# A change to a kernel

A Trainium2 kernel in Tile for eight cores. Each change is traced through the code before it is run; then its result is given, and at the end why.

## The inputs

From the reference program:

~~~python
D_MODEL = 2048
BATCH = 1
SEQ = 256
DEPTH = 1
MIX_WIDTH = D_MODEL
CONV_WIDTH = MIX_WIDTH // 2
CONV_GROUPS = 8
CONV_K = 3
ATTN_WIDTH = MIX_WIDTH - CONV_WIDTH
N_DIFF_HEADS = 8
DIFF_DK = ATTN_WIDTH // N_DIFF_HEADS // 2
DIFF_DV = 2 * DIFF_DK
FFN_DIM = 5632
Q_BLOCK = 128
EPS = 1e-6
IN_COLS = 3 * CONV_WIDTH + 3 * ATTN_WIDTH
kernel_name = "hybrid_conv_diffattn_macaron_block"
_drawn_inputs = setup_float32
def setup_float32(seed: int = 0) -> dict:
    key = jax.random.key(0)
    ks = jax.random.split(key, 20)
    f32 = jnp.float32
    def w(k, shape, fan_in):
        return jax.random.normal(k, shape, f32) * fan_in ** -0.5
    def gain(k, shape):
        return 1.0 + 0.05 * jax.random.normal(k, shape, f32)
    return {
        "x": jax.random.normal(ks[0], (BATCH, SEQ, D_MODEL), f32),
        "ffn1_norm": gain(ks[1], (DEPTH, D_MODEL)),
        "ffn1_w_gate": w(ks[2], (DEPTH, D_MODEL, FFN_DIM), D_MODEL),
        "ffn1_w_up": w(ks[3], (DEPTH, D_MODEL, FFN_DIM), D_MODEL),
        "ffn1_w_down": w(ks[4], (DEPTH, FFN_DIM, D_MODEL), FFN_DIM),
        "mix_norm": gain(ks[5], (DEPTH, D_MODEL)),
        "w_in": w(ks[6], (DEPTH, D_MODEL, IN_COLS), D_MODEL),
        "conv_w": w(ks[7], (DEPTH, CONV_K, CONV_WIDTH), CONV_K),
        "lambda_q1": 0.1 * jax.random.normal(ks[8], (DEPTH, DIFF_DK), f32),
        "lambda_k1": 0.1 * jax.random.normal(ks[9], (DEPTH, DIFF_DK), f32),
        "lambda_q2": 0.1 * jax.random.normal(ks[10], (DEPTH, DIFF_DK), f32),
        "lambda_k2": 0.1 * jax.random.normal(ks[11], (DEPTH, DIFF_DK), f32),
        "subln_w": gain(ks[12], (DEPTH, DIFF_DV)),
        "w_out": w(ks[13], (DEPTH, MIX_WIDTH, D_MODEL), MIX_WIDTH),
        "ffn2_norm": gain(ks[14], (DEPTH, D_MODEL)),
        "ffn2_w_gate": w(ks[15], (DEPTH, D_MODEL, FFN_DIM), D_MODEL),
        "ffn2_w_up": w(ks[16], (DEPTH, D_MODEL, FFN_DIM), D_MODEL),
        "ffn2_w_down": w(ks[17], (DEPTH, FFN_DIM, D_MODEL), FFN_DIM),
        "final_norm": gain(ks[18], (D_MODEL,)),
    }
def setup_float32(seed=0):
    import zlib
    import numpy as np
    out = dict(_drawn_inputs(seed))
    spreads = {}
    factors = {'lambda_k1': 8.0, 'lambda_q2': 8.0, 'subln_w': 2.925, 'ffn2_norm': 3.661}
    for name, (base, spread) in spreads.items():
        noise = np.random.default_rng([zlib.crc32(name.encode()), seed]).standard_normal(out[name].shape)
        drawn = base * np.exp(spread * noise) if base else spread * noise
        out[name] = __import__('jax').numpy.asarray(drawn.astype(out[name].dtype))
    for name, factor in factors.items():
        out[name] = (out[name] * factor).astype(out[name].dtype)
    return out
def setup_inputs():
    return {k: jnp.asarray(v).astype(jnp.bfloat16) for k, v in setup_float32(0).items()}
~~~

## The kernel

This version passes the check below.

~~~python
import ml_dtypes
import numpy as np
from concourse import mybir
import concourse.bass as bass
ALL = [list(range(8))]
A8 = ("core_a", "core_b", "hbm")
F32 = mybir.dt.float32
BF = mybir.dt.bfloat16
I32 = mybir.dt.int32
ACTF = mybir.ActivationFunctionType
ALU = mybir.AluOpType
AX = mybir.AxisListType
ENG = mybir.EngineType
EPS = 1e-6
D = 2048
NK = 16
FF = 704
def input_shard_spec():
    return {
        "ffn1_w_gate": (None, None, A8),
        "ffn1_w_up": (None, None, A8),
        "ffn1_w_down": (None, A8, None),
        "w_in": (None, None, "core_a"),
        "w_out": (None, None, A8),
        "ffn2_w_gate": (None, None, A8),
        "ffn2_w_up": (None, None, A8),
        "ffn2_w_down": (None, None, A8),
    }
def _const_tables():
    t = np.zeros((128, 272), np.float32)
    t[:, 0:128] = np.eye(128)
    for p in range(128):
        t[p, 128 + p % 16] = 1.0
    q = np.arange(128)[:, None]
    k = np.arange(128)[None, :]
    t[:, 144:272] = np.where(k <= q, 0.0, -1e30)
    m = np.zeros((8, 128, 2), np.float32)
    m[:4, :, 0] = 1.0
    m[4:, :, 1] = 1.0
    return t.astype(ml_dtypes.bfloat16), m
class Event:
    def __init__(self):
        self.time = None
class Emitter:
    def __init__(self):
        self.t = 0.0
        self.c = 0.0
        self.eng = {}
        self.procs = []
        self.n = 0
    def spawn(self, gen, prio, at=None):
        self.n += 1
        self.procs.append([prio, self.n, self.t if at is None else at, gen])
    def prio(self, v):
        self.cur[0] = v
    def left(self, more=0.0):
        return max(0.0, self.c + more - self.t)
    def run(self):
        while self.procs:
            def wake(p):
                if isinstance(p[2], Event):
                    return None if p[2].time is None else p[2].time
                return p[2]
            known = [(wake(p), p) for p in self.procs if wake(p) is not None]
            ready = [p for w, p in known if w <= self.t + 1e-9]
            if not ready:
                self.t = min(w for w, _ in known)
                continue
            p = min(ready, key=lambda p: (p[0], p[1]))
            self.c = self.t
            self.cur = p
            try:
                v = next(p[3])
            except StopIteration:
                self.procs.remove(p)
                continue
            p[2] = v if isinstance(v, Event) else self.t + v
class Timed:
    def __init__(self, em, eng, key, fixed, per):
        self.em, self.engine, self.key, self.fixed, self.per = em, eng, key, fixed, per
        em.eng[key] = 0.0
    def __getattr__(self, name):
        f = getattr(self.engine, name)
        def call(*a, **kw):
            r = f(*a, **kw)
            o = a[0] if a else kw["out"]
            if name == "tensor_reduce":
                o = a[1]
            n = 1
            for d in list(o.shape)[1:]:
                n *= int(d)
            em = self.em
            end = max(em.c + 0.12, em.eng[self.key]) + self.fixed + n * self.per
            em.eng[self.key] = em.c = end
            return r
        return call
HOP = 2.35
def kernel(tc, ins, outs):
    nc = tc.nc
    out = outs[0]
    em = Emitter()
    V = Timed(em, nc.vector, "V", 0.065, 1 / 960)
    S = Timed(em, nc.scalar, "S", 0.1, 1 / 1220)
    G, T = nc.gpsimd, nc.tensor
    tab_np, msk_np = _const_tables()
    tab_d = nc.inline_tensor(tab_np, name="ctab")
    msk_d = nc.inline_tensor(msk_np, name="cmsk")
    pid_s = nc.sync.partition_id()
    pid_g = nc.gpsimd.partition_id()
    def sync_after(later, earlier):
        tc.add_manual_dep(later.ins, earlier.ins.name,
                          mybir.DependencyInfo(mybir.DependencyClass.Sync, mybir.DependencyReason.DATA),
                          reason="dma pacing")
    with (
        tc.sbuf_pool(name="wp", bufs=1) as wp,
        tc.sbuf_pool(name="cp", bufs=1) as cp,
        tc.sbuf_pool(name="ap", bufs=1) as ap,
        tc.sbuf_pool(name="sp", bufs=2) as sp,
        tc.psum_pool(name="pp", bufs=3) as pp,
        tc.manual_schedule(engines={ENG.PE, ENG.Activation, ENG.DVE, ENG.Pool, ENG.SP}),
    ):
        def bank(h, name):
            print("PRED", name, round(em.t, 2))
            return pp.tile([128, 512], F32, tag=f"g{h}", name=name)
        def bank_bf(h, name):
            return pp.tile([128, 1024], BF, tag=f"g{h}", name=name)
        def obank(name):
            print("PRED", name, round(em.t, 2))
            return pp.tile([128, 512], F32, tag="o", name=name, bufs=2)
        def mm(o, lhsT, rhs, n, start, stop):
            T.matmul(o, lhsT=lhsT, rhs=rhs, start=start, stop=stop, skip_group_check=True)
            em.t += max(n, 50) / 1950.0
            em.c = em.t + 0.05
        def tr(o, in_, idn):
            T.transpose(o, in_, idn)
            em.t += 128 / 1950.0
            em.c = em.t + 0.05
        def hop():
            return em.left(HOP + (0.9 if clock[0] > em.c else 0.0))
        def until(t):
            return max(0.0, t - em.t)
        warm = cp.tile([128, 512], BF, name="warm")
        nc.vector.memset(warm[:], 0.0)
        tab = cp.tile([128, 272], BF, name="tab")
        vec1 = cp.tile([16, 128], BF, name="vec1")
        nc.scalar.dma_start(out=tab[:], in_=tab_d[:, :])
        nc.scalar.dma_start(out=vec1[:], in_=ins["ffn1_norm"][0].rearrange("(a b) -> a b", b=128))
        nc.scalar.preload_act_table(ACTF.Exp)
        ident = tab[:, 0:128]
        sel1 = tab[:, 128:144]
        cmask = tab[:, 144:272]
        big = [ap.tile([128, 6144], BF, name=f"big{h}") for h in range(2)]
        x_sb = [cp.tile([128, D], BF, name=f"x{h}") for h in range(2)]
        rcv = [big[h][:, 2048:4096] for h in range(2)]
        yag = [big[h][:, 2048:4096].rearrange("p (r f) -> p r f", r=8) for h in range(2)]
        hag1 = [big[h][:, 4096:6144].rearrange("p (r f) -> p r f", r=8) for h in range(2)]
        aag = [big[h][:].rearrange("p (r f) -> p r f", r=8) for h in range(2)]
        fin_t = [ap.tile([128, 8, 129], F32, name=f"fin{h}") for h in range(2)]
        hag2 = [fin_t[h][:, :, 0:128].bitcast(BF) for h in range(2)]
        xin = ins["x"]
        for c in range(2):
            nc.sync.dma_start(out=x_sb[0][:, 1024 * c:1024 * c + 1024], in_=xin[0, 0:128, 1024 * c:1024 * c + 1024])
        pace = []
        arrive = {}
        clock = [1.6]
        def wload(out_ap, in_ap, nbytes, key=None, depth=3):
            d = nc.sync.dma_start(out=out_ap, in_=in_ap)
            if len(pace) >= depth + 6:
                sync_after(d, pace[-depth])
            pace.append(d)
            clock[0] += nbytes / 330e3
            if key is not None:
                arrive[key] = clock[0] + 1.0
            return d
        def load_gu(f, first=False):
            wg = ins[f + "_w_gate"][0].rearrange("(k p) c -> p k c", p=128)
            wu = ins[f + "_w_up"][0].rearrange("(k p) c -> p k c", p=128)
            tiles = []
            for i in range(8):
                w = wp.tile([128, 2, 2, FF], BF, tag=f"gu{i}", name=f"gu{i}_{f}")
                wload(w[:, :, 0, :], wg[:, 2 * i:2 * i + 2, :], 128 * 2 * FF * 2)
                wload(w[:, :, 1, :], wu[:, 2 * i:2 * i + 2, :], 128 * 2 * FF * 2, (f, "gu", i))
                tiles.append(w)
                if i == 0 and first:
                    nc.sync.dma_start(out=x_sb[1][:], in_=xin[0, 128:256, :])
                    clock[0] += 1.6
            return tiles
        clock[0] += 1.6
        gu1 = load_gu("ffn1", True)
        vecs = cp.tile([128, 128], BF, name="vecs")
        nc.vector.memset(vecs[:], 0.0)
        nc.gpsimd.dma_start(out=vecs[0:16, :], in_=ins["mix_norm"][0].rearrange("(a b) -> a b", b=128))
        nc.gpsimd.dma_start(out=vecs[16:18, :],
                            in_=ins["ffn2_norm"][0, bass.ds(pid_g * 256, 256)].rearrange("(i b) -> i b", b=128))
        nc.gpsimd.dma_start(out=vecs[18:19, :], in_=ins["subln_w"][:, :])
        for k in range(3):
            nc.gpsimd.dma_start(out=vecs[20 + 2 * k:22 + 2 * k, :],
                                in_=ins["conv_w"][0, k, bass.ds((pid_g % 4) * 256, 256)].rearrange("(i b) -> i b", b=128))
        selown = cp.tile([128, 16], BF, name="selown")
        nc.gpsimd.dma_start(out=selown[:], in_=tab_d[:, bass.ds(pid_g * 16, 16)])
        msk = cp.tile([128, 2], F32, name="msk")
        nc.gpsimd.dma_start(out=msk[:], in_=msk_d[bass.ds(pid_g, 1), :, :].rearrange("a p c -> (a p) c"))
        lamv = cp.tile([128, 4, 64], BF, name="lamv")
        for i, n in enumerate(["lambda_q1", "lambda_k1", "lambda_q2", "lambda_k2"]):
            nc.gpsimd.dma_start(out=lamv[:, i, :], in_=ins[n][:, :].to_broadcast([128, 64]))
        gfin = cp.tile([128, 256], BF, name="gfin")
        nc.gpsimd.dma_start(out=gfin[:],
                            in_=ins["final_norm"][bass.ds(pid_g * 256, 256)].unsqueeze(0).to_broadcast([128, 256]))
        wd1_t = wp.tile([128, 6, D], BF, tag="wd", name="wd1")
        wdv = ins["ffn1_w_down"][0]
        for k in range(6):
            n = 128 if k < 5 else 64
            wload(wd1_t[0:n, k, :], wdv[128 * k:128 * k + n, :], n * D * 2, ("wd1", k))
        win = wp.tile([128, 4, 4, 3, 256], BF, name="win")
        wi_v = ins["w_in"][0].rearrange("(kk k p) (j c) -> kk p k j c", p=128, k=4, j=3)
        off = nc.sync.snap((pid_s % 4) * 256)
        for j in range(3):
            for kk in range(4):
                wload(win[:, kk, :, j, :], wi_v[kk, :, :, j, bass.ds(off, 256)], 128 * 4 * 256 * 2, ("win", j))
        wo = wp.tile([128, 16, 256], BF, name="wo")
        wov = ins["w_out"][0].rearrange("(k p) c -> p k c", p=128)
        for i in range(2):
            wload(wo[:, 8 * i:8 * i + 8, :], wov[:, 8 * i:8 * i + 8, :], 128 * D * 2, ("wo", i))
        late = {}
        def load_wd2():
            w = wp.tile([128, 8, 6, 256], BF, tag="wd", name="wd2")
            v = ins["ffn2_w_down"][0]
            for r in range(8):
                wload(w[:, r, 0:5, :], v[r * FF:r * FF + 640, :].rearrange("(c p) n -> p c n", p=128), 128 * 5 * 512)
            wload(w[0:64, :, 5, :], v.rearrange("(r q) n -> q r n", q=FF)[640:704, :, :], 64 * 8 * 512, ("wd2", 0))
            return w
        ones_f = cp.tile([128, 128], F32, name="ones_f")
        nc.vector.memset(ones_f[:], 1.0)
        g1T = cp.tile([128, 16], F32, name="g1T")
        epsD = cp.tile([128, 1], F32, name="epsD")
        nc.vector.memset(epsD[:], EPS)
        gT = cp.tile([128, 32], F32, name="gT")
        sel25 = cp.tile([128, 16], BF, name="sel25")
        qz = [ap.tile([128, 2, 2, 128], BF, name=f"qz{h}") for h in range(2)]
        aT1 = [ap.tile([128, 6, 128], BF, tag=f"aT{h}", name=f"aT_{h}") for h in range(2)]
        for h in range(2):
            G.memset(qz[h][:], 0.0)
            G.memset(aT1[h][64:128, 5, :], 0.0)
        kT = ap.tile([128, 2, 256], BF, name="kT")
        u = ap.tile([128, 2, 258], BF, name="u")
        G.memset(u[:], 0.0)
        v_sb = [ap.tile([128, 2, 128], BF, name=f"v{h}") for h in range(2)]
        rB = {(n, h): ap.tile([128, 128], F32, name=f"rB_{n}{h}") for n in ("x", "f1", "mx") for h in range(2)}
        rc = {(n, h): ap.tile([128, 1], F32, name=f"rc_{n}{h}") for n in ("x", "mx") for h in range(2)}
        ssr = [ap.tile([8, 128], F32, name=f"ssr{h}") for h in range(2)]
        x2 = [ap.tile([128, 2, 128], F32, name=f"x2_{h}") for h in range(2)]
        xtok = [ap.tile([128, 256], F32, name=f"xtok{h}") for h in range(2)]
        xres = [ap.tile([128, 8, 2, 16], F32, name=f"xres{h}") for h in range(2)]
        def warmup(n):
            wb = obank("warm_ps")
            for i in range(n):
                T.matmul(wb[:, 0:256], lhsT=warm[:, 0:128], rhs=warm[:, 0:256], start=True, stop=True, skip_group_check=True)
        warmup(12)
        def load_g1():
            ps = bank_bf(1, "ps_vec1")
            T.transpose(ps[:, 0:16], vec1[:], ident[0:16, 0:16])
            V.tensor_copy(g1T[:], ps[:, 0:16])
        def rsqrt(dst, src, n, p, w, nm):
            xs = sp.tile([128, 16], F32, tag="nr_x", name=f"nrx_{nm}")[0:p, 0:w]
            t = sp.tile([128, 16], F32, tag="nr_t", name=f"nrt_{nm}")[0:p, 0:w]
            V.tensor_scalar(xs, src, 1.0 / n, EPS, op0=ALU.mult, op1=ALU.add)
            yield em.left()
            V.tensor_scalar(dst.bitcast(I32), xs.bitcast(I32), -0.5, float(0x5F3759DF), op0=ALU.mult, op1=ALU.add)
            yield em.left()
            for _ in range(2):
                V.tensor_tensor(t, dst, dst, op=ALU.mult)
                yield em.left()
                V.scalar_tensor_tensor(t, t, -0.5, xs, op0=ALU.mult, op1=ALU.mult)
                yield em.left()
                V.scalar_tensor_tensor(dst, t, 1.5, dst, op0=ALU.add, op1=ALU.mult)
                yield em.left()
        gmix = cp.tile([128, NK, 16], F32, name="gmix")
        lr = cp.tile([128, 8], F32, name="lr")
        nlam = cp.tile([128, 1], F32, name="nlam")
        subl = cp.tile([128, 1], F32, name="subl")
        cdiag = cp.tile([128, 3, 2, 128], BF, name="cdiag")
        identf = cp.tile([128, 128], F32, name="identf")
        def late_consts():
            ps = pp.tile([128, 1024], BF, tag="o", name="ps_vec", bufs=2)
            T.transpose(ps[:, 0:128], vecs[:], ident)
            V.tensor_copy(gT[:], ps[:, 0:32])
            V.tensor_copy(gmix[:], gT[:, 0:16].unsqueeze(2).to_broadcast([128, NK, 16]))
            lp = sp.tile([128, 2, 64], F32, name="lp", bufs=1)
            V.tensor_tensor(lp[:, 0, :], lamv[:, 0, :], lamv[:, 1, :], op=ALU.mult)
            V.tensor_tensor(lp[:, 1, :], lamv[:, 2, :], lamv[:, 3, :], op=ALU.mult)
            V.tensor_reduce(lr[:, 0:2], lp[:], axis=AX.X, op=ALU.add)
            S.activation(lr[:, 2:4], lr[:, 0:2], ACTF.Exp)
            V.tensor_scalar(nlam[:], lr[:, 3:4], lr[:, 2:3], -0.2, op0=ALU.subtract, op1=ALU.add)
            V.tensor_scalar(subl[:], gT[:, 18:19], msk[:, 1:2], 0.8, op0=ALU.mult, op1=ALU.mult)
            for k in range(3):
                for i in range(2):
                    V.tensor_scalar(cdiag[:, k, i, :], ident, gT[:, 20 + 2 * k + i:21 + 2 * k + i], msk[:, 0:1],
                                    op0=ALU.mult, op1=ALU.mult)
            V.tensor_copy(identf[:], ident)
            V.tensor_scalar(sel25[:], sel1, 0.25, None, op0=ALU.mult)
        rbev = {(n, h): Event() for n in ("x", "f1", "mx", "tok") for h in range(2)}
        def spread(n, h):
            dg = sp.tile([128, 128], F32, tag="dgf", name=f"dgf_{n}{h}")
            V.tensor_scalar(dg[:], ident, rc[(n, h)][:, 0:1], None, op0=ALU.mult)
            yield em.left()
            b = obank(f"sp_{n}{h}")
            mm(b[:, 0:128], ones_f[:], dg[:], 512, True, True)
            V.tensor_copy(rB[(n, h)][:], b[:, 0:128])
            rbev[(n, h)].time = em.c
        hT1 = {}
        ht_ready = {}
        def first_norm(h):
            x = x_sb[h]
            hT = sp.tile([128, NK, 128], BF, tag="part", bufs=3, name=f"hT1_{h}")
            hT1[h] = hT
            ss = sp.tile([128, 8], F32, tag="ss", name=f"ss{h}")
            for q4 in range(4):
                ps = bank_bf(h, f"psx{h}{q4}")
                for c in range(4):
                    c2 = q4 * 4 + c
                    tr(ps[:, c * 128:c * 128 + 128], x[:, c2 * 128:c2 * 128 + 128], ident)
                if h == 0 and q4 == 0:
                    load_g1()
                V.tensor_tensor(hT[:, 4 * q4:4 * q4 + 4, :], ps[:, 0:512].rearrange("p (c t) -> p c t", c=4),
                                g1T[:, 4 * q4:4 * q4 + 4].unsqueeze(2).to_broadcast([128, 4, 128]), op=ALU.mult)
                ht_ready[(h, q4)] = em.c
                em.c = em.t
                j1 = sp.tile([128, 256], F32, tag="sq", name=f"j1{h}{q4}")
                S.activation(j1[:].bitcast(BF), x[:, 512 * q4:512 * q4 + 512], ACTF.Square, accum_out=ss[:, q4:q4 + 1])
                yield 0
            def stats():
                V.tensor_reduce(ss[:, 4:5], ss[:, 0:4], axis=AX.X, op=ALU.add)
                yield from rsqrt(rc[("x", h)][:], ss[:, 4:5], D, 128, 1, f"x{h}")
                yield from spread("x", h)
            em.spawn(stats(), 0, at=em.t + 3.0)
        def swiglu_evac(*a):
            ev = Event()
            em.spawn(swiglu_gen(ev, *a), 0, at=em.c)
            return ev
        def swiglu_gen(ev, g, u_, r, dst, p, w, nm):
            yield rbev[r]
            r = rB[r]
            rb = r[0:p, :] if w == 128 else r[0:p, :].unsqueeze(1).to_broadcast([p, w // 128, 128])
            def v3(a):
                return a if w == 128 else a.rearrange("p (c t) -> p c t", t=128)
            tm = sp.tile([128, w], F32, tag=f"tm{w}", name=f"tm_{nm}", bufs=3)[0:p, :]
            th = sp.tile([128, w], F32, tag=f"th{w}", name=f"th_{nm}", bufs=3)[0:p, :]
            V.tensor_tensor(v3(tm), v3(g), rb, op=ALU.mult)
            S.activation(th, tm, ACTF.Tanh, scale=0.5)
            yield em.left()
            V.scalar_tensor_tensor(tm, th, 1.0, tm, op0=ALU.add, op1=ALU.mult)
            V.tensor_tensor(dst, v3(tm), v3(u_), op=ALU.mult)
            ev.time = em.c
        def gate_up1(h):
            w, aT, f = gu1, aT1[h], "ffn1"
            while (h, 3) not in ht_ready:
                yield 0.05
            t = hT1[h]
            r_ = ("x", h)
            b0, b1, b2 = bank(h, f"g_f1{h}"), bank(h, f"u_f1{h}"), bank(h, f"t_f1{h}")
            b3 = obank(f"v_f1{h}")
            for k in range(NK):
                ta = max(arrive[(f, "gu", k // 2)], ht_ready[(h, k // 4)] + 0.1)
                if ta > em.t:
                    yield ta - em.t
                wk, r = w[k // 2][:, k % 2, :, :], t[:, k, :]
                for m in range(10):
                    if m < 8:
                        gu_, i = m // 4, m % 4
                        o, l = (b0, b1)[gu_][:, i * 128:i * 128 + 128], wk[:, gu_, i * 128:i * 128 + 128]
                    else:
                        i = m - 8
                        o, l = b2[:, i * 128:i * 128 + 128], wk[:, i, 512:640]
                    mm(o, l, r, 128, k == 0 and m in (0, 4, 8), k == NK - 1)
                    if m in (3, 7, 9):
                        yield 0
            evs = [swiglu_evac(b0[:, 256 * g:256 * g + 256], b1[:, 256 * g:256 * g + 256], r_, aT[:, 2 * g:2 * g + 2, :],
                               128, 256, f"a{g}_f1{h}") for g in range(2)]
            evs.append(swiglu_evac(b2[:, 0:128], b2[:, 128:256], r_, aT[:, 4, :], 128, 128, f"b_f1{h}"))
            for k in range(NK):
                wk, r = w[k // 2][:, k % 2, :, :], t[:, k, :]
                for i in range(2):
                    mm(b3[64 * i:64 * i + 64, 0:128], wk[:, i, 640:704], r, 64, k == 0, k == NK - 1)
            evs.append(swiglu_evac(b3[0:64, 0:128], b3[64:128, 0:128], r_, aT[0:64, 5, :], 64, 128, f"c_f1{h}"))
            for e in evs:
                yield e
        def after(evs, f, *a):
            for e in evs if isinstance(evs, tuple) else (evs,):
                yield e
            f(*a)
        def gate_up2(h, send):
            w, aT, f = late["gu"], aT1[h], "ffn2"
            t = hag2[h]
            r_ = ("mx", h)
            for g in range(2):
                b = bank(h, f"gu{g}_f2{h}")
                for k in range(NK):
                    ta = arrive[(f, "gu", k // 2)]
                    if ta > em.t:
                        yield ta - em.t
                    wk, r = w[k // 2][:, k % 2, :, :], t[:, k // 2, (k % 2) * 128:(k % 2) * 128 + 128]
                    for gu_ in range(2):
                        for i in range(2):
                            c = 2 * g + i
                            mm(b[:, gu_ * 256 + i * 128:gu_ * 256 + i * 128 + 128], wk[:, gu_, c * 128:c * 128 + 128], r,
                               128, k == 0 and gu_ == 0 and i == 0, k == NK - 1)
                    yield 0
                ev = swiglu_evac(b[:, 0:256], b[:, 256:512], r_, aT[:, 2 * g:2 * g + 2, :], 128, 256, f"g{g}_f2{h}")
            em.spawn(after(ev, send, 0), 0)
            b = bank(h, f"gu2_f2{h}")
            for k in range(NK):
                wk, r = w[k // 2][:, k % 2, :, :], t[:, k // 2, (k % 2) * 128:(k % 2) * 128 + 128]
                for i in range(2):
                    mm(b[:, i * 128:i * 128 + 128], wk[:, i, 512:640], r, 128, k == 0 and i == 0, k == NK - 1)
                if k % 2:
                    yield 0
            ev1 = swiglu_evac(b[:, 0:128], b[:, 128:256], r_, aT[:, 4, :], 128, 128, f"b_f2{h}")
            b3 = bank(h, f"gu3_f2{h}")
            for k in range(NK):
                wk, r = w[k // 2][:, k % 2, :, :], t[:, k // 2, (k % 2) * 128:(k % 2) * 128 + 128]
                for i in range(2):
                    mm(b3[64 * i:64 * i + 64, 0:128], wk[:, i, 640:704], r, 64, k == 0, k == NK - 1)
            ev2 = swiglu_evac(b3[0:64, 0:128], b3[64:128, 0:128], r_, aT[0:64, 5, :], 64, 128, f"c_f2{h}")
            em.spawn(after((ev1, ev2), send, 1), 0)
            yield 0
        def down1(h, part):
            aT = aT1[h]
            r_ = rc[("x", h)][:, 0:1]
            def one(b, n, k):
                p = 64 if k == 5 else 128
                mm(b[:], aT[0:p, k, :], wd1_t[0:p, k, n * 512:n * 512 + 512], 512, k == 0, k == 5)
            def evac(b, n):
                sl = slice(n * 512, n * 512 + 512)
                if n == 3:
                    S.activation(part[:, 1536:1792], b[:, 0:256], ACTF.Copy, scale=r_)
                    V.tensor_scalar(part[:, 1792:2048], b[:, 256:512], r_, None, op0=ALU.mult)
                elif n == 1:
                    V.tensor_scalar(part[:, sl], b[:], r_, None, op0=ALU.mult)
                else:
                    S.activation(part[:, sl], b[:], ACTF.Copy, scale=r_)
            if h == 0:
                bs = [bank(h, f"o{n}_f1{h}") for n in range(2)] + [obank(f"o{n}_f1{h}") for n in range(2, 4)]
                for k in range(4):
                    ta = arrive[("wd1", k)]
                    if ta > em.t:
                        yield ta - em.t
                    for n in range(4):
                        one(bs[n], n, k)
                        yield 0
                ta = arrive[("wd1", 5)]
                if ta > em.t:
                    yield ta - em.t
                for n in range(4):
                    one(bs[n], n, 4)
                    one(bs[n], n, 5)
                    evac(bs[n], n)
                    late[("p_ready", h)] = em.c
                    yield 0
            else:
                for n in range(4):
                    b = obank(f"o{n}_f1{h}")
                    for k in range(6):
                        one(b, n, k)
                        if k % 2 == 1 and k < 5:
                            yield 0
                    evac(b, n)
                    late[("p_ready", h)] = em.c
                    yield 0
        with tc.collective(
            replica_groups=ALL,
            shared_outs=[t[:] for t in big + fin_t + ssr + xres] + [rB[("f1", h)][:] for h in range(2)],
            sems=20,
        ) as cc:
            sems = list(cc.sems)
            def xchg(dst, src, **kw):
                s1 = sems.pop()
                inc = cc.remote_dma_broadcast_einops(dst, src, remote_sem=s1, **kw)
                cc.wait_inc(s1, inc, acquire=[dst])
            def f1_exchange(h):
                nm = f"f1{h}"
                part = late[("part", h)]
                r = rcv[h]
                xchg(r, part[:], rearrange="R (S t) f -> S (R t) f")
                b = bank(h, f"red_{nm}")
                xs = x_sb[h]
                for c in range(NK):
                    mm(b[:, c * 16:c * 16 + 16], xs[:, c * 128:c * 128 + 128], selown[:], 16, c == 0, False)
                em.c = late[("p_ready", h)]
                yield hop()
                for c in range(NK):
                    mm(b[:, c * 16:c * 16 + 16], r[:, c * 128:c * 128 + 128], sel25[:], 16, False, c == NK - 1)
                hh = sp.tile([128, 256], BF, tag="hh", name=f"hh_{nm}")
                V.tensor_tensor(hh[:], b[:, 0:256], gmix[:].rearrange("p c t -> p (c t)"), op=ALU.mult)
                xchg(hag1[h], hh[:], repeat="R p f -> S p R f")
                c0 = em.c
                y = sp.tile([128, 256], F32, tag="y1", name=f"y_{nm}")
                V.tensor_copy(y[:], b[:, 0:256])
                sq = sp.tile([128, 256], F32, tag="sq", name=f"sq_{nm}")
                S.activation(sq[:], b[:, 0:256], ACTF.Square)
                rd = sp.tile([128, 16], F32, tag="rd", name=f"rd_{nm}")
                V.tensor_reduce(rd[:], sq[:].rearrange("p (c t) -> p t c", t=16), axis=AX.X, op=ALU.add)
                def stats():
                    yield 0
                    b2 = obank(f"st_{nm}")
                    mm(b2[:, 0:16], ones_f[:], rd[:], 100, True, True)
                    se = sp.tile([128, 16], F32, tag="se", name=f"se_{nm}")
                    yield from rsqrt(se[:], b2[:, 0:16], D, 128, 16, nm)
                    xchg(rB[("f1", h)][:].rearrange("p (r t) -> p r t", r=8), se[:], repeat="R p f -> S p R f")
                    xchg(xres[h][:].rearrange("p r i t -> p r (i t)"), y[:].rearrange("p (s f) -> p s f", s=8),
                         rearrange="R p S f -> S p R f")
                    rbev[("f1", h)].time = em.c + 1.4
                em.spawn(stats(), 0, at=em.c)
                em.c = c0
                yield hop()
            def attn_head(h, i, fin, ob, vr):
                q = qz[h]
                nk = 128 * (h + 1)
                sb = bank(h, f"sc{h}{i}")
                for c2 in range(2):
                    o = sb[:, c2 * 256:c2 * 256 + nk]
                    mm(o, q[:, i, c2, :], kT[:, i, 0:nk], nk, c2 == 0, False)
                    mm(sb[:, c2 * 256 + nk - 128:c2 * 256 + nk], ident, cmask, 128, False, c2 == 1)
                mx = sp.tile([128, 8], F32, tag=f"mx{i}", name=f"mx{h}{i}")
                pr_ = sp.tile([128, 2, 256], BF, tag=f"pr{i}", name=f"pr{h}{i}", bufs=1)
                dg = sp.tile([128, 2, 128], BF, tag=f"dg{i}", name=f"dg{h}{i}", bufs=1)
                V.tensor_reduce(mx[:, 0:2], sb[:].rearrange("p (c k) -> p c k", c=2)[:, :, 0:nk], axis=AX.X, op=ALU.max,
                                negate=True)
                for c2 in range(2):
                    S.activation(pr_[:, c2, 0:nk], sb[:, c2 * 256:c2 * 256 + nk], ACTF.Exp,
                                 bias=mx[:, c2:1 + c2], accum_out=mx[:, 4 + c2:5 + c2])
                V.reciprocal(mx[:, 6:8], mx[:, 4:6])
                V.tensor_scalar(dg[:, 0, :], ident, mx[:, 6:7], None, op0=ALU.mult)
                V.tensor_scalar(dg[:, 1, :], ident, mx[:, 7:8], nlam[:, 0:1], op0=ALU.mult, op1=ALU.mult)
                yield em.left()
                ab = bank(h, f"ab{h}{i}")
                for kb in range(h + 1):
                    for c2 in range(2):
                        mm(ab[:, kb * 128:kb * 128 + 128], pr_[:, c2, kb * 128:kb * 128 + 128], dg[:, c2, :], 128,
                           kb == 0 and c2 == 0, c2 == 1)
                aTb = sp.tile([128, 2, 128], BF, tag=f"aTb{i}", name=f"aTb{h}{i}", bufs=1)
                V.tensor_copy(aTb[:, 0:h + 1, :], ab[:, 0:nk].rearrange("p (b t) -> p b t", t=128))
                yield em.left()
                if vr.time is None or vr.time > em.t:
                    yield vr
                if not ob:
                    ob.append(obank(f"ob{h}"))
                for kb in range(h + 1):
                    mm(ob[0][:, i * 128:i * 128 + 128], aTb[:, kb, :], v_sb[kb][:, i, :], 128, len(ob) == 1 and kb == 0, kb == h)
                ob.append(None)
                fin.time = em.t
            def mixer(h):
                t = hag1[h]
                q = qz[h]
                r_ = rB[("f1", h)]
                pb = [bank(h, f"pj{i}{h}") for i in range(3)]
                P0 = sp.tile([128, 2, 128], F32, tag="P0", name=f"P0_{h}")
                vT = sp.tile([128, 2, 128], BF, tag="vT", name=f"vT_{h}")
                ob = []
                tk = slice(h * 128, h * 128 + 128)
                vr = Event()
                fins = [Event(), Event()]
                def tile_mm(j, i, o, st):
                    ta = arrive[("win", j)]
                    if ta > em.t:
                        yield ta - em.t
                    for k in range(NK):
                        mm(o, win[:, k // 4, k % 4, j, i * 128:i * 128 + 128], t[:, :, k * 16:k * 16 + 16], 128,
                           st and k == 0, k == NK - 1)
                        if k % 4 == 3:
                            yield 0
                for i in range(2):
                    for j in range(2):
                        yield from tile_mm(j, i, pb[i][:, j * 128:j * 128 + 128], j == 0)
                    src = pb[i][:, 0:128]
                    yield rbev[("f1", h)]
                    for c2 in range(2):
                        pr = slice(64 * c2, 64 * c2 + 64)
                        V.scalar_tensor_tensor(q[pr, i, c2, :], src[pr, :], 0.125, r_[pr, :], op0=ALU.mult, op1=ALU.mult)
                    V.tensor_tensor(kT[:, i, tk], pb[i][:, 128:256], r_[:], op=ALU.mult)
                    em.spawn(attn_head(h, i, fins[i], ob, vr), 1 + h, at=em.c)
                    V.tensor_tensor(P0[:, i, :], src, r_[:], op=ALU.mult)
                for i in range(2):
                    yield from tile_mm(2, i, pb[2][:, i * 128:i * 128 + 128], i == 0)
                V.tensor_tensor(vT[:], pb[2][:, 0:256].rearrange("p (i t) -> p i t", i=2),
                                r_[:].unsqueeze(1).to_broadcast([128, 2, 128]), op=ALU.mult)
                yield em.left()
                pv = bank_bf(h, f"pv{h}")
                for i in range(2):
                    tr(pv[:, i * 128:i * 128 + 128], vT[:, i, :], ident)
                S.copy(v_sb[h][:], pv[:, 0:256].rearrange("p (i t) -> p i t", i=2))
                V.tensor_tensor(u[:, :, 2 + h * 128:130 + h * 128], kT[:, :, tk], vT[:], op=ALU.mult)
                vr.time = em.c
                yield em.left()
                bc = bank(h, f"cv{h}")
                for i in range(2):
                    for k in range(3):
                        mm(bc[:, i * 128:i * 128 + 128], cdiag[:, k, i, :],
                           u[:, i, h * 128 + k:h * 128 + k + 128], 128, i == 0 and k == 0, k == 2)
                yc = sp.tile([128, 256], F32, tag="yc", name=f"yc_{h}")
                V.tensor_tensor(yc[:], P0[:].rearrange("p i t -> p (i t)"), bc[:, 0:256], op=ALU.mult)
                for i in range(2):
                    yield fins[i]
                os_ = sp.tile([128, 256], BF, tag="os", name=f"os{h}")
                jq = sp.tile([128, 256], F32, tag="sq", name=f"jq{h}")
                st = sp.tile([128, 8], F32, tag="st", name=f"st{h}")
                ob = ob[0]
                for i in range(2):
                    S.activation(jq[:, i * 128:i * 128 + 128], ob[:, i * 128:i * 128 + 128], ACTF.Square,
                                 accum_out=st[:, i:i + 1])
                c0 = em.c
                S.copy(os_[:], ob[:, 0:256])
                em.c = c0
                yield from rsqrt(st[:, 4:6], st[:, 0:2], 128, 128, 2, f"at{h}")
                dr = sp.tile([128, 2, 128], BF, tag="dr", name=f"dr{h}")
                for i in range(2):
                    V.tensor_scalar(dr[:, i, :], ident, st[:, 4 + i:5 + i], None, op0=ALU.mult)
                yield em.left()
                bt = bank(h, f"bt{h}")
                for i in range(2):
                    mm(bt[:, i * 128:i * 128 + 128], os_[:, i * 128:i * 128 + 128], dr[:, i, :], 128, i == 0, True)
                yT = sp.tile([128, 256], BF, tag="yT", name=f"yT{h}")
                V.scalar_tensor_tensor(yT[:], bt[:, 0:256], subl[:, 0:1], yc[:], op0=ALU.mult, op1=ALU.add)
                xchg(yag[h], yT[:], repeat="R p f -> S p R f")
                yield hop()
                bx = bank(h, f"wo{h}")
                for k in range(NK):
                    for i in range(2):
                        mm(bx[:, i * 128:i * 128 + 128], wo[:, k, i * 128:i * 128 + 128],
                           yag[h][:, k // 2, (k % 2) * 128:(k % 2) * 128 + 128], 128, k == 0 and i == 0, k == NK - 1)
                    if k % 4 == 3:
                        yield 0
                V.tensor_tensor(x2[h][:].rearrange("p i (r t) -> p i r t", r=8),
                                bx[:, 0:256].rearrange("p (i r t) -> p i r t", i=2, r=8),
                                xres[h][:].rearrange("p r i t -> p i r t"), op=ALU.add)
                hh = sp.tile([128, 256], BF, tag="hh", name=f"hh_mx{h}")
                V.tensor_scalar(hh[:, 0:128], x2[h][:, 0, :], gT[:, 16:17], None, op0=ALU.mult)
                S.activation(hh[:, 128:256], x2[h][:, 1, :], ACTF.Copy, scale=gT[:, 17:18])
                c0 = em.c
                xchg(hag2[h], hh[:], repeat="R p f -> S p R f")
                sq = sp.tile([128, 256], F32, tag="sq", name=f"sq_mx{h}")
                S.activation(sq[:], x2[h][:].rearrange("p i t -> p (i t)"), ACTF.Square)
                def stats():
                    b = obank(f"ssp{h}")
                    for i in range(2):
                        mm(b[0:1, 0:128], ones_f[:, 0:1], sq[:, i * 128:i * 128 + 128], 512, i == 0, i == 1)
                    row = sp.tile([1, 128], F32, tag="row", name=f"row{h}")
                    V.tensor_copy(row[:], b[0:1, 0:128])
                    xchg(ssr[h][:], row[:], repeat="R t f -> S (R t) f")
                    yield hop()
                    b = obank(f"ssc{h}")
                    mm(b[:, 0:1], ssr[h][:], ones_f[0:8, 0:1], 64, True, True)
                    yield from rsqrt(rc[("mx", h)][:], b[:, 0:1], D, 128, 1, f"mx{h}")
                    yield from spread("mx", h)
                    yield 1.0
                    b = obank(f"xt{h}")
                    for i in range(2):
                        T.transpose(b[:, i * 128:i * 128 + 128], x2[h][:, i, :], identf[:])
                    S.copy(xtok[h][:], b[:, 0:256])
                    V.tensor_scalar(rc[("mx", h)][:], rc[("mx", h)][:], 0.25, None, op0=ALU.mult)
                    rbev[("tok", h)].time = em.c
                em.spawn(stats(), 0, at=em.c)
                em.c = c0
                yield hop()
            gu1_done = [Event(), Event()]
            dn1_done = [Event(), Event()]
            gu2_done = [Event(), Event()]
            def half(h):
                em.spawn(first_norm(h), 1 + h, at=3.4 + 4.5 * h)
                yield 3.6 + 4.5 * h
                yield from gate_up1(h)
                gu1_done[h].time = em.t
                if h == 1:
                    clock[0] = max(clock[0], em.t)
                    late["gu"] = load_gu("ffn2")
                part = sp.tile([128, D], BF, tag="part", bufs=3, name=f"part_f1{h}")
                late[("part", h)] = part
                yield from down1(h, part)
                if h == 1:
                    clock[0] = max(clock[0], em.t)
                    late["wd"] = load_wd2()
                em.prio(0)
                yield from f1_exchange(h)
                em.prio(1 + h)
                yield from mixer(h)
                def send(piece):
                    c = slice(0, 4) if piece == 0 else slice(4, 6)
                    dst = aag[h][:, :, 0:512] if piece == 0 else aag[h][:, :, 512:768]
                    xchg(dst, aT1[h][:, c, :].rearrange("p c t -> p (c t)"), repeat="R p f -> S p R f")
                em.prio(5 + h)
                yield from gate_up2(h, send)
                gu2_done[h].time = em.t
                if h == 0:
                    yield gu2_done[1]
                yield max(0.0, arrive[("wd2", 0)] - em.t)
                if h == 1:
                    nc.scalar.preload_act_table(ACTF.Sqrt)
                w = late["wd"]
                bd = obank(f"dn{h}")
                for c in range(6):
                    p = 64 if c == 5 else 128
                    for r in range(8):
                        mm(bd[:, 0:256], aag[h][0:p, r, c * 128:c * 128 + 128], w[0:p, r, c, :], 256,
                           c == 0 and r == 0, c == 5 and r == 7)
                        if r % 4 == 3:
                            yield 0
                yield rbev[("tok", h)]
                x3 = sp.tile([128, 256], F32, tag="y1", name=f"x3_{h}")
                V.scalar_tensor_tensor(x3[:], bd[:, 0:256], rc[("mx", h)][:, 0:1], xtok[h][:], op0=ALU.mult, op1=ALU.add)
                msg = sp.tile([128, 129], F32, tag="msg", name=f"msg{h}")
                jq = sp.tile([128, 256], F32, tag="sq", name=f"jf{h}")
                S.activation(jq[:], x3[:], ACTF.Square, accum_out=msg[:, 128:129])
                V.tensor_tensor(msg[:, 0:128].bitcast(BF), x3[:], gfin[:], op=ALU.mult)
                f = fin_t[h]
                xchg(f[:], msg[:], repeat="R p f -> S p R f")
                yield hop()
                rf = sp.tile([128, 4], F32, tag="rf", name=f"rf{h}")
                V.tensor_reduce(rf[:, 0:1], f[:, :, 128:129].rearrange("p r f -> p (r f)"), axis=AX.X, op=ALU.add)
                S.activation(rf[:, 1:2], rf[:, 0:1], ACTF.Sqrt, scale=1.0 / D, bias=epsD[:, 0:1])
                V.reciprocal(rf[:, 2:3], rf[:, 1:2])
                fo = sp.tile([128, 8, 256], BF, tag="part", bufs=3, name=f"fo{h}")
                orow = out[0, h * 128:h * 128 + 128, :]
                V.tensor_scalar(fo[:, 0:2, :], hag2[h][:, 0:2, :], rf[:, 2:3], None, op0=ALU.mult)
                S.activation(fo[:, 2:4, :], hag2[h][:, 2:4, :], ACTF.Copy, scale=rf[:, 2:3])
                nc.sync.dma_start(out=orow[:, 0:1024], in_=fo[:, 0:4, :].rearrange("p r f -> p (r f)"))
                V.tensor_scalar(fo[:, 4:6, :], hag2[h][:, 4:6, :], rf[:, 2:3], None, op0=ALU.mult)
                S.activation(fo[:, 6:8, :], hag2[h][:, 6:8, :], ACTF.Copy, scale=rf[:, 2:3])
                nc.sync.dma_start(out=orow[:, 1024:2048], in_=fo[:, 4:8, :].rearrange("p r f -> p (r f)"))
            def consts():
                yield 14.0
                late_consts()
            em.spawn(half(0), 1)
            em.spawn(half(1), 2)
            em.spawn(consts(), 0)
            em.run()
~~~

## The check

Each version is built for the chip and then run in the instruction-level simulator with its race detector on. The run must end, and the outputs must be finite and agree with the reference within bounds. A version can fail by a data race, a semaphore race, a deadlock, NaN or inf, wrong values, a read of memory that it has not written, or a refusal by the build. The simulator fills memory that was never written with NaN and refuses most reads of bytes that still belong to an earlier tile. Tile gives a tile its slot at its first write; tiles of one tag take their slots in the order in which the code first writes them, while other ready work may be reordered; a deadlock over slots is found when the kernel is built. The race detector takes semaphore waits and drains, with what follows from them, as order. Queue order serves between TensorE's matmuls and transposes, except in the row-tile case below; on another engine it does not order a compute instruction's write after an earlier compute instruction's read, whatever the distance. It also counts as data races, when nothing orders them, two engines on one PSUM bank and 32-partition quadrant, reads included; two matmuls from different row tiles of one tiling mode into one bank and quadrant; and two Pool instructions in which different Q7 cores both read or both write the same 16 partitions, the cores being counted from each operand's start partition. A wait on an engine's compute instruction covers its earlier compute instructions. Most reads of SBUF or PSUM bytes last written under another tensor's name are refused, padding included.

## Change 1, to the kernel above

~~~diff
--- before.py
+++ after.py
@@ -53,6 +53,8 @@
         self.procs.append([prio, self.n, self.t if at is None else at, gen])
     def prio(self, v):
         self.cur[0] = v
+    def free(self, key):
+        return max(0.0, self.c - self.t, self.eng[key] - self.t - 0.05)
     def left(self, more=0.0):
         return max(0.0, self.c + more - self.t)
     def run(self):
@@ -170,7 +172,7 @@
             pace.append(d)
             clock[0] += nbytes / 330e3
             if key is not None:
-                arrive[key] = clock[0] + 1.0
+                arrive[key] = clock[0] + 0.9
             return d
         def load_gu(f, first=False):
             wg = ins[f + "_w_gate"][0].rearrange("(k p) c -> p k c", p=128)
@@ -321,14 +323,22 @@
                     tr(ps[:, c * 128:c * 128 + 128], x[:, c2 * 128:c2 * 128 + 128], ident)
                 if h == 0 and q4 == 0:
                     load_g1()
-                V.tensor_tensor(hT[:, 4 * q4:4 * q4 + 4, :], ps[:, 0:512].rearrange("p (c t) -> p c t", c=4),
-                                g1T[:, 4 * q4:4 * q4 + 4].unsqueeze(2).to_broadcast([128, 4, 128]), op=ALU.mult)
+                em.c = em.t + 0.05
+                if q4 % 2 == 0:
+                    V.tensor_tensor(hT[:, 4 * q4:4 * q4 + 4, :], ps[:, 0:512].rearrange("p (c t) -> p c t", c=4),
+                                    g1T[:, 4 * q4:4 * q4 + 4].unsqueeze(2).to_broadcast([128, 4, 128]), op=ALU.mult)
+                else:
+                    for c in range(4):
+                        S.activation(hT[:, 4 * q4 + c, :], ps[:, c * 128:c * 128 + 128], ACTF.Copy,
+                                     scale=g1T[:, 4 * q4 + c:4 * q4 + c + 1])
+                        em.c -= 0.12
                 ht_ready[(h, q4)] = em.c
-                em.c = em.t
-                j1 = sp.tile([128, 256], F32, tag="sq", name=f"j1{h}{q4}")
-                S.activation(j1[:].bitcast(BF), x[:, 512 * q4:512 * q4 + 512], ACTF.Square, accum_out=ss[:, q4:q4 + 1])
                 yield 0
             def stats():
+                for q4 in range(4):
+                    j1 = sp.tile([128, 256], F32, tag="sq", name=f"j1{h}{q4}")
+                    S.activation(j1[:].bitcast(BF), x[:, 512 * q4:512 * q4 + 512], ACTF.Square, accum_out=ss[:, q4:q4 + 1])
+                    yield em.free("S")
                 V.tensor_reduce(ss[:, 4:5], ss[:, 0:4], axis=AX.X, op=ALU.add)
                 yield from rsqrt(rc[("x", h)][:], ss[:, 4:5], D, 128, 1, f"x{h}")
                 yield from spread("x", h)
@@ -340,6 +350,7 @@
         def swiglu_gen(ev, g, u_, r, dst, p, w, nm):
             yield rbev[r]
             r = rB[r]
+            yield em.free("V")
             rb = r[0:p, :] if w == 128 else r[0:p, :].unsqueeze(1).to_broadcast([p, w // 128, 128])
             def v3(a):
                 return a if w == 128 else a.rearrange("p (c t) -> p c t", t=128)
@@ -347,8 +358,9 @@
             th = sp.tile([128, w], F32, tag=f"th{w}", name=f"th_{nm}", bufs=3)[0:p, :]
             V.tensor_tensor(v3(tm), v3(g), rb, op=ALU.mult)
             S.activation(th, tm, ACTF.Tanh, scale=0.5)
-            yield em.left()
+            yield em.free("V")
             V.scalar_tensor_tensor(tm, th, 1.0, tm, op0=ALU.add, op1=ALU.mult)
+            yield em.free("V")
             V.tensor_tensor(dst, v3(tm), v3(u_), op=ALU.mult)
             ev.time = em.c
         def gate_up1(h):
@@ -372,20 +384,20 @@
                         i = m - 8
                         o, l = b2[:, i * 128:i * 128 + 128], wk[:, i, 512:640]
                     mm(o, l, r, 128, k == 0 and m in (0, 4, 8), k == NK - 1)
-                    if m in (3, 7, 9):
+                    if m in (3, 7):
                         yield 0
+                for i in range(2):
+                    mm(b3[64 * i:64 * i + 64, 0:128], wk[:, i, 640:704], r, 64, k == 0, k == NK - 1)
+                yield 0
             evs = [swiglu_evac(b0[:, 256 * g:256 * g + 256], b1[:, 256 * g:256 * g + 256], r_, aT[:, 2 * g:2 * g + 2, :],
                                128, 256, f"a{g}_f1{h}") for g in range(2)]
             evs.append(swiglu_evac(b2[:, 0:128], b2[:, 128:256], r_, aT[:, 4, :], 128, 128, f"b_f1{h}"))
-            for k in range(NK):
-                wk, r = w[k // 2][:, k % 2, :, :], t[:, k, :]
-                for i in range(2):
-                    mm(b3[64 * i:64 * i + 64, 0:128], wk[:, i, 640:704], r, 64, k == 0, k == NK - 1)
             evs.append(swiglu_evac(b3[0:64, 0:128], b3[64:128, 0:128], r_, aT[0:64, 5, :], 64, 128, f"c_f1{h}"))
             for e in evs:
                 yield e
+        h2_sent = [Event(), Event()]
         def after(evs, f, *a):
-            for e in evs if isinstance(evs, tuple) else (evs,):
+            for e in (evs if isinstance(evs, tuple) else (evs,)) + (h2_sent[1],):
                 yield e
             f(*a)
         def gate_up2(h, send):
@@ -525,9 +537,11 @@
                 dg = sp.tile([128, 2, 128], BF, tag=f"dg{i}", name=f"dg{h}{i}", bufs=1)
                 V.tensor_reduce(mx[:, 0:2], sb[:].rearrange("p (c k) -> p c k", c=2)[:, :, 0:nk], axis=AX.X, op=ALU.max,
                                 negate=True)
+                yield em.free("S")
                 for c2 in range(2):
                     S.activation(pr_[:, c2, 0:nk], sb[:, c2 * 256:c2 * 256 + nk], ACTF.Exp,
                                  bias=mx[:, c2:1 + c2], accum_out=mx[:, 4 + c2:5 + c2])
+                yield em.free("V")
                 V.reciprocal(mx[:, 6:8], mx[:, 4:6])
                 V.tensor_scalar(dg[:, 0, :], ident, mx[:, 6:7], None, op0=ALU.mult)
                 V.tensor_scalar(dg[:, 1, :], ident, mx[:, 7:8], nlam[:, 0:1], op0=ALU.mult, op1=ALU.mult)
@@ -665,7 +679,7 @@
             dn1_done = [Event(), Event()]
             gu2_done = [Event(), Event()]
             def half(h):
-                em.spawn(first_norm(h), 1 + h, at=3.4 + 4.5 * h)
+                em.spawn(first_norm(h), 1 + h, at=3.5 + 4.5 * h)
                 yield 3.6 + 4.5 * h
                 yield from gate_up1(h)
                 gu1_done[h].time = em.t
@@ -678,7 +692,7 @@
                 if h == 1:
                     clock[0] = max(clock[0], em.t)
                     late["wd"] = load_wd2()
-                em.prio(0)
+                em.prio(-1)
                 yield from f1_exchange(h)
                 em.prio(1 + h)
                 yield from mixer(h)
@@ -686,6 +700,7 @@
                     c = slice(0, 4) if piece == 0 else slice(4, 6)
                     dst = aag[h][:, :, 0:512] if piece == 0 else aag[h][:, :, 512:768]
                     xchg(dst, aT1[h][:, c, :].rearrange("p c t -> p (c t)"), repeat="R p f -> S p R f")
+                h2_sent[h].time = em.t
                 em.prio(5 + h)
                 yield from gate_up2(h, send)
                 gu2_done[h].time = em.t
~~~

### Trace

1. The hunks, in order.
- `Emitter.free`: new helper giving a delay from the modelled engine clocks. Emission time only.
- `wload`: the `arrive` offset goes from 1.0 to 0.9. Emission time only.
- `first_norm`: odd `q4` chunks of `hT` (tag `part`) are now written by four ScalarE copies from `psx` (tag `g{h}`). The four `j1` squares (tag `sq`, into `ss`) move into `stats()`.
- `swiglu_gen`: `free("V")` yields.
- `gate_up1`: the `b3` matmuls (tag `o`, `bufs=2`) move from a loop after the k loop into the k loop.
- `after`/`h2_sent`: the FFN2 sends also wait for `h2_sent[1]`.
- `attn_head`: two yields between the max, the exponentials and the reciprocal.
- `half`: `first_norm` starts at 3.5 instead of 3.4, the priority becomes -1 around `f1_exchange`, and `h2_sent[h].time = em.t` is added.

2. `free` and the 0.9. Both only change when Python emits. `eng` has the keys "V" and "S", created in `Timed.__init__`, and the calls use only those. Real load completion is tracked through the tile dependency, not `arrive`. Nothing here reads data early.

3. `first_norm`, odd chunks. Does every column of `hT` still get written, by a legal instruction? `q4`=0 and 2 write blocks 0-3 and 8-11 on VectorE. `q4`=1 and 3 write 4-7 and 12-15, one per `c`. The scale `g1T[:, 4*q4+c:...+1]` is a [128,1] fp32 SBUF operand, which the Trainium skill's ScalarE page allows as a per-partition scale, and `in_` is bf16 PSUM, readable by ScalarE at element alignment. `g1T` is written by `load_g1()` at `h == 0 and q4 == 0`, before the first such copy. Each `psx` tile has one reading engine after its transposes, so no second engine meets it. Closed.

4. The squares. `ss[:, 0:4]` is filled in the four-trip loop before `V.tensor_reduce(ss[:, 4:5], ss[:, 0:4], ...)`, in the same generator, so write precedes read in the code and the dependency is tracked. `j1` rotates over two `sq` slots and nothing reads it. The values stand. What does change is the time: `stats()` now needs four ScalarE passes before the reduce, so `spread` comes later.

5. `b3`, flags first. `mm(b3[64*i:64*i+64, 0:128], ..., k == 0, k == NK - 1)`: at k=0 the two starts touch partitions 0-63 and 64-127, which are different quadrants, so by the Trainium skill's PSUM page neither clears the other's bits. k=7 accumulates and k=15 ends the group. Contraction covers 128 partitions for both, so they are column tiles, not different row tiles. The numbers are right.

6. `b3`, slots. Tag `o` has two slots, used by `warm_ps`, `v_f10`, `v_f11`, `sp_x0`, `sp_x1`, `ps_vec` and others. Formerly `v_f1{h}` was first written after the k loop. Now it takes its slot at k=0 and keeps it until `c_f1{h}` is evacuated after k=15. Which tile of tag `o` comes third after `warm_ps`? The emitter clock decides the code order, so it is run by hand.

7. Half 0. `first_norm(0)` starts at 3.5. Four chunks of four transposes take 16 × 128/1950 = 1.05, ending at 4.55; `stats(0)` is spawned for 7.55. Gate/up arrivals: one `wload` is 360448 bytes, 1.092 of clock. From 3.2, pair 0 ends at 5.385, so `arrive` is 6.285. After the 1.6 for `x_sb[1]`, pair 1 arrives at 10.07, and pair 7 at about 23.2. So k=0 starts at 6.285, and one k costs 10 × 0.0656 + 2 × 0.0328 = 0.72. `v_f10` is first written near 7.0; k=1 ends near 7.73; k=2 waits until 10.07.

8. Half 1. `first_norm(1)` starts at 8.0 and ends its transposes near 9.05. `ht_ready[(1, 0)]` is about 8.26 + 0.05 + 0.12 + 0.6 = 9.03. `gate_up1(1)` leaves its polling loop once `(1, 3)` is set, near 9.1, and k=0 needs only pair 0 (6.285) and 9.13. Half 0, the higher-priority PE user, sleeps until 10.07. So k=0 of half 1 runs from about 9.13 to 9.85 and `v_f11` is first written near 9.8.

9. `sp_x0`. `stats(0)` runs from 7.55 at the earliest. Each square is modelled as 0.12 + 0.1 + 512/1220 = 0.64, and the yield holds until that end, so four take it to at least 10.1. Contention with the ScalarE copies of `first_norm(1)` only makes this later. Then come the reduce and eight `rsqrt` operations of roughly 0.19 each, giving about 11.8, and one `dg` operation. `mm(b[:, 0:128], ones_f[:], dg[:], ...)` into `sp_x0` is emitted near 12. The margin over 9.8 is above 2, far more than the rounding.

10. The order in tag `o` is therefore `warm_ps`, `v_f10`, `v_f11`, `sp_x0`. `warm_ps` has no reader and ends with its matmuls, so its slot goes to a later tile. `v_f10` and `v_f11` then hold both slots when `sp_x0` asks for one. Can either be released first?
- `v_f10` is read by `swiglu_evac(b3[0:64, 0:128], b3[64:128, 0:128], r_, ...)`, whose `V.tensor_tensor(v3(tm), v3(g), rb, ...)` reads `rB[("x", 0)]`. That is written only by `V.tensor_copy(rB[(n, h)][:], b[:, 0:128])` from `sp_x0`.
- `v_f11` needs `rB[("x", 1)]`, from `sp_x1`, which is first written after `sp_x0` in the same tag.
Thus `sp_x0` waits for a slot that only readers depending on `sp_x0` or a later tile can free. The cycle runs through data, so reordering other ready work does not break it. Even the 14.0 transpose into `ps_vec` comes too late to matter.

11. Could another PSUM slot serve? Tags `g0` and `g1` have three banks each and `o` two: 3 + 3 + 2 = 8 banks, all that exist, and `obank` fixes `bufs=2`. No.

12. The remaining places. `after` waits for `h2_sent[1]`, set before `gate_up2(1)`; half 0 reads `aag` only after `gu2_done[1]`, set later still, and the sends have priority 0, so they are emitted first. In `attn_head` the max, exponentials and reciprocal keep their order through `mx`, and VectorE's read of `sb` is ordered before ScalarE's by `bias=mx[...]`. Priority -1 only sorts earlier. No further fault was found there.

13. Weighing: one fault, met at build time on every schedule that keeps the tag order: `v_f10` and `v_f11` occupy both `o` slots while `sp_x0`, needed to evacuate them, waits behind. The forecast is a slot deadlock found by the build.

Verdict before the run: it deadlocks (chance of passing: 4 in 100).

### Result

The version deadlocked.

~~~text
concourse.bass_interp.DeadlockException: Deadlock detected!
Tile ps_vec_464 (needed by I-465, InstMatmult from kernel.py::287) is waiting for a slot of tag 'o' of pool 'pp' (bufs=2); all of that tag's slots are held by v_f10_295, v_f11_359.
Tile gu1_ffn2_967 (needed by I-968, InstDMACopy from kernel.py::169) is waiting for a slot of tag 'gu1' of pool 'wp' (bufs=1); all of that tag's slots are held by gu1_ffn1_134.
If the tiles on a line above must be live at the same time, raise bufs= for their tag or give some of them another tag.
Core 0, ins I-466, InstTensorCopy from kernel.py::87 deadlocked waiting for instruction I-465, InstMatmult from kernel.py::287 to complete in instruction I-466
Core 0, ins I-467, InstTensorCopy from kernel.py::87 deadlocked waiting for instruction I-466, InstTensorCopy from kernel.py::87 to complete in instruction I-467
Core 0, ins I-469, InstTensorTensor from kernel.py::87 deadlocked waiting for instruction I-467, InstTensorCopy from kernel.py::87 to start in instruction I-469
Core 0, ins I-474, InstTensorScalarPtr from kernel.py::87 deadlocked waitin
~~~

## Trying a fix

Step 10 found this fault: v_f10_295 and v_f11_359 hold both slots of 'o'. The message corrects its waiter: ps_vec_464 queues first, in I-465, with sp_x0 likely behind it. The gu1_ffn2_967 line is likely a consequence. A repair can keep `b3` out of 'o'; `b2` has 256 unused columns.

~~~diff
--- before.py
+++ after.py
@@ -371,5 +371,5 @@
             r_ = ("x", h)
             b0, b1, b2 = bank(h, f"g_f1{h}"), bank(h, f"u_f1{h}"), bank(h, f"t_f1{h}")
-            b3 = obank(f"v_f1{h}")
+            b3 = b2[:, 256:384]
             for k in range(NK):
                 ta = max(arrive[(f, "gu", k // 2)], ht_ready[(h, k // 4)] + 0.1)
@@ -388,5 +388,5 @@
                         yield 0
                 for i in range(2):
-                    mm(b3[64 * i:64 * i + 64, 0:128], wk[:, i, 640:704], r, 64, k == 0, k == NK - 1)
+                    mm(b3[64 * i:64 * i + 64, 0:128], wk[:, i, 640:704], r, 64, False, k == NK - 1)
                 yield 0
             evs = [swiglu_evac(b0[:, 256 * g:256 * g + 256], b1[:, 256 * g:256 * g + 256], r_, aT[:, 2 * g:2 * g + 2, :],
~~~

No tile waiting for `rB` remains in tag 'o', so `ps_vec` and `sp_x0` get slots. In `b2` the m=8 start at k=0 clears the whole bank on all quadrants, so the unstarted `b3` matmuls overwrite at k=0 and then accumulate in disjoint columns. Full contraction rows avoid a row-tile race, and no bank is added. What remains is a fault hidden by the deadlock, such as the three `tm` slots under the new yields; the emission estimate leaves room there. Chance of passing: 86 in 100.

The patched version passed the check.

The run confirms that with `b3` in `b2`, tag `o` no longer deadlocks and the moved accumulation gives right values; the patched version was not run on a chip. It does not test the hunks one by one or show how close the `tm` slots come to filling. The patch cures the fault for the check and keeps the moved matmuls. It gives up early release: `b2` now stays held until the `c_f1{h}` evacuation as well. No other place needs mending.

## Why change 1 failed

The deciding rule, from the check, is that a tile takes its slot at its first write, in code order within its tag. Before the change the `b3` matmuls followed the k loop, so `v_f1{h}` took its slot only after `sp_x0` and `sp_x1` had written `rB[("x", h)]` and released theirs. The move put that first write at k=0, ahead of the tiles on which its own evacuation depends.

On a chip. The build stops while the instructions are being ordered, so no program exists and nothing reaches a chip.

The trace in hindsight. The forecast was right. Steps 6 to 8 and the cycle through `rB` in step 10 decided it.

Step 9 is false in "into `sp_x0` is emitted near 12". The message has `ps_vec` waiting while `v_f10` and `v_f11` hold the slots, so `sp_x0` comes after `ps_vec`, which is emitted at 14.0 or later. The estimate gave no time to the eight ScalarE copies of `first_norm(1)`, modelled at about 0.2 each, which queue among the four squares; step 9 says only that they make it later. It also left out PE overshoot at the chain's yields once pair 1 arrives at 10.07.

Step 10 is false in "`warm_ps`, `v_f10`, `v_f11`, `sp_x0`" and in "too late to matter": the fourth tile is `ps_vec`. The cycle through `rB` stands.

The load times, 0.72 per k and 9.8 for `v_f11` recount correctly. Step 12 named no second fault, and the patched version's pass shows none.

To carry over. When a matmul group moves earlier, find the new first write of its PSUM tile. If the evacuation which frees it needs a later tile of the same tag, check that a slot remains or comes free for that tile and for every tile first written before it. Count all tiles live at once against `bufs`.
